# A change to a kernel

A Trainium2 kernel in raw Bass. Each change is traced through the code before it is run; then its result is given, and at the end why.

## The inputs

From the reference program:

~~~python
D_MODEL = 1024
BATCH = 1
SEQ = 512
DEPTH = 1
RET_HEADS = 4
RET_QK_DIM = 128
RET_V_DIM = 256
MLSTM_HEADS = 4
MLSTM_QK_DIM = 128
MLSTM_V_DIM = 256
CONV_WIDTH = 4
CHUNK = 128
ROPE_BASE = 10000.0
N_GROUPS = 4
EXPERTS_PER_GROUP = 8
N_EXPERTS = N_GROUPS * EXPERTS_PER_GROUP
TOP_K = 2
D_EXPERT = 512
MOE_BLOCK = 128
NORM_EPS = 1e-6
RET_QK = RET_HEADS * RET_QK_DIM
RET_V = RET_HEADS * RET_V_DIM
M_QK = MLSTM_HEADS * MLSTM_QK_DIM
M_V = MLSTM_HEADS * MLSTM_V_DIM
IN_SPLITS = (RET_QK, RET_QK, RET_V, RET_V, M_QK, M_QK, M_V, M_V, MLSTM_HEADS, MLSTM_HEADS, D_MODEL, D_MODEL)
D_IN = RET_QK * 2 + RET_V * 2 + M_QK * 2 + M_V * 2 + MLSTM_HEADS * 2 + D_MODEL * 2
kernel_name = "hybrid_retention_mlstm_hmoe"
_drawn_inputs = setup_inputs
def setup_inputs(seed: int = 0) -> dict:
    key = jax.random.key(seed)
    ks = jax.random.split(key, 24)
    L, D = DEPTH, D_MODEL
    def nrm(k, shape, scale):
        return jax.random.normal(k, shape, jnp.float32) * scale
    return {
        "x": nrm(ks[0], (BATCH, SEQ, D), 1.0),
        "norm_mix_w": 1.0 + nrm(ks[1], (L, D), 0.02),
        "w_in": nrm(ks[2], (L, D, D_IN), D ** -0.5),
        "ret_gn_w": 1.0 + nrm(ks[3], (L, RET_V), 0.02),
        "w_ret_branch": nrm(ks[4], (L, RET_V, D), RET_V ** -0.5),
        "mlstm_conv_w": nrm(ks[5], (L, CONV_WIDTH, 1, 2 * M_QK), CONV_WIDTH ** -0.5),
        "mlstm_conv_b": nrm(ks[6], (L, 2 * M_QK), 0.01),
        "b_igate": nrm(ks[7], (L, MLSTM_HEADS), 0.1),
        "b_fgate": jnp.linspace(3.0, 6.0, MLSTM_HEADS, dtype=jnp.float32)[None, :] + nrm(ks[8], (L, MLSTM_HEADS), 0.1),
        "mlstm_gn_w": 1.0 + nrm(ks[9], (L, M_V), 0.02),
        "w_mlstm_branch": nrm(ks[10], (L, M_V, D), M_V ** -0.5),
        "w_out": nrm(ks[11], (L, D, D), D ** -0.5),
        "norm_ffn_w": 1.0 + nrm(ks[12], (L, D), 0.02),
        "w_group": nrm(ks[13], (L, D, N_GROUPS), D ** -0.5),
        "b_group": nrm(ks[14], (L, N_GROUPS), 0.01),
        "w_expert_router": nrm(ks[15], (L, D, N_EXPERTS), D ** -0.5),
        "b_expert_router": nrm(ks[16], (L, N_EXPERTS), 0.01),
        "w_gate": nrm(ks[17], (L, N_EXPERTS, D, D_EXPERT), D ** -0.5),
        "w_up": nrm(ks[18], (L, N_EXPERTS, D, D_EXPERT), D ** -0.5),
        "w_down": nrm(ks[19], (L, N_EXPERTS, D_EXPERT, D), D_EXPERT ** -0.5),
        "norm_final_w": 1.0 + nrm(ks[20], (D,), 0.02),
    }
def setup_inputs(seed=0):
    import zlib
    import numpy as np
    out = dict(_drawn_inputs(seed))
    spreads = {}
    factors = {'ret_gn_w': 16.858,
     'mlstm_conv_b': 4.263,
     'b_igate': 64.0,
     'mlstm_gn_w': 10.724,
     'b_group': 16.979,
     'b_expert_router': 14.912,
     'norm_final_w': 8.726,
     'norm_ffn_w': 5.019}
    for name, (base, spread) in spreads.items():
        noise = np.random.default_rng([zlib.crc32(name.encode()), seed]).standard_normal(out[name].shape)
        drawn = base * np.exp(spread * noise) if base else spread * noise
        out[name] = jnp.asarray(drawn.astype(out[name].dtype))
    for name, factor in factors.items():
        out[name] = (out[name] * factor).astype(out[name].dtype)
    return out
~~~

## The kernel

This version passes the check below. Parts that the changes do not touch are left out, as marked.

~~~python
import concourse.bass as bass
from concourse import mybir
from contextlib import ExitStack
F32 = mybir.dt.float32
F32R = mybir.dt.float32r
F16 = mybir.dt.float16
I32 = mybir.dt.int32
ALU = mybir.AluOpType
ACT = mybir.ActivationFunctionType
AX = mybir.AxisListType
P = 128
T = 512
D = 1024
TT = T // P
KD = D // P
H = 4
DK = 128
DV = 256
DA = DV + 1
NE, NG, EG = 32, 4, 8
FE = 512
KF = FE // P
CAP = 64
ROUNDS = T // CAP
EPS = 1e-6
BIG = 1e30
NO_TOKEN = 1024
KB = 1024
C_RQ, C_RK, C_RV, C_RG = 0, 512, 1024, 2048
C_MQ, C_MK, C_MV, C_MO = 3072, 3584, 4096, 5120
C_IF, C_GR, C_GM = 6144, 6152, 7176
B_RQ, B_RK, B_MQ, B_MK, B_RV, B_MV, B_RG, B_GR, B_GM, B_MO, B_WR, B_WM, B_WO = 0, 1, 2, 3, 4, 6, 8, 10, 12, 14, 16, 18, 20
BLOCKS = 22
IN_COLS = [C_RQ, C_RK, C_MQ, C_MK, C_RV, C_RV + 512, C_MV, C_MV + 512, C_RG, C_RG + 512,
           C_GR, C_GR + 512, C_GM, C_GM + 512, C_MO, C_MO + 512]
CHANNEL_MAJOR = {B_MQ, B_MK, B_GR, B_GR + 1, B_GM, B_GM + 1, B_WR, B_WR + 1, B_WM, B_WM + 1}
RING = 4
FAST = (B_MV, B_GR, B_RG, B_GM, B_MO)
F0 = B_MV
U_11, U_21, U_T1, U_22, U_T2, U_T3, U_T4 = range(7)
PRODUCTS = 7
FAST_ENTRIES = 2 * PRODUCTS * len(FAST)
FAST_HALVES = FAST_ENTRIES
ENTRIES = 4 * (BLOCKS - 2 * len(FAST)) + FAST_ENTRIES
# ... lines 45 to 51 stand in the diff
DECAY_EXPS = (10, 11, 12, 13)
QUERIES = (12, 13, 15, 20)
HALF = P // 2
LEAD = RING - 1
WAKE = 22
MIX_RAW = 3
MOE_RAW = 22
PAIRS = NE // 2
PAIR_CHUNKS = 12
R_CHUNKS = PAIR_CHUNKS * PAIRS
GUEST = 4
K_KDEC = 0
K_TOK = K_KDEC + H
K_LIMIT = K_TOK + TT
K_IDENT = 16
K_RMASK = K_IDENT + P
K_NOTYET = K_RMASK + H * P
K_BEFORE = K_NOTYET + P
K_QDEC = K_BEFORE + P
K_COS = K_QDEC + H * P
K_SIN = K_COS + TT * 64
K_SLOT = K_SIN + TT * 64
K_PRIO = K_SLOT + CAP
K_SELH = K_PRIO + NE
K_END = K_SELH + H * P
K_ROW = K_END
K_ALL = K_ROW + T
GAMMA = [1.0 - 2.0 ** (-5.0 - h) for h in range(H)]
def hybrid_block(nc, x, norm_mix_w, w_in, ret_gn_w, w_ret, conv_w, conv_b, b_i, b_f, mlstm_gn_w, w_mlstm, w_out,
                 norm_ffn_w, w_group, b_group, w_router, b_router, w_gate, w_up, w_down, norm_final_w, consts, out):
    ctx = ExitStack()
    with ctx:
        base = -(-nc.sbuf_base // 64) * 64
        def at(name, kib, shape, dt=F32):
            return nc.alloc_sbuf_tensor_at(name, shape, dt, offset=base + int(kib * KB))
        def sem(name):
            return ctx.enter_context(nc.semaphore(name))
        TOP = 206.8125
        hTh = at("hTh", 0, [P, KD, T], F32R)
        hTl = at("hTl", 16, [P, KD, T], F32R)
        mixTh = at("mixTh", 0, [P, KD, T], F32R)
        mixTl = at("mixTl", 16, [P, KD, T], F32R)
        rqn = at("rqn", 32, [P, TT, 512])
        rqT = at("rqT", 40, [P, H, T])
        rkT = at("rkT", 48, [P, H, T])
        rkn = at("rkn", 56, [P, TT, 512])
        dT = at("dT", 48, [P, H, T])
        Cst = at("Cst", 40, [P, H, DA])
        retTh = at("retTh", 32, [P, KD, T], F32R)
        retTl = at("retTl", 48, [P, KD, T], F32R)
        mrgTh = at("mrgTh", 32, [P, KD, T], F32R)
        mrgTl = at("mrgTl", 48, [P, KD, T], F32R)
        rvo = at("rvo", 64, [P, TT, D])
        msg = at("msg", 40, [P, 4, 512])
        convx = [at(f"convx{s}", k, [P, 4, 3 + T]) for s, k in enumerate((80, 128))]
        rtmp = at("rtmp", 88.25, [P, 2, 512])
        Rst = at("Rst", 88.25, [P, H, DV])
        csg = at("csg", 92.25, [P, T])
        selh = at("selh", 92.25, [H, H * P])
        rsg = [at(f"rsg{s}", k, [P, 512]) for s, k in enumerate((194 + K_QDEC * 4 / KB, 194 + K_COS * 4 / KB, 194 + K_RMASK * 4 / KB, 44.0625))]
        first21 = at("first21", TOP, [P, 4, 256], F32R)
        first21f = at("first21f", TOP + 4, [P, 4, 256])
        first21l = at("first21l", TOP + 4, [P, 4, 256], F32R)
        second = at("second", TOP + 8, [P, 4, 256], F32R)
        secondf = at("secondf", TOP + 12, [P, 4, 256])
        secondl = at("secondl", TOP + 12, [P, 4, 256], F32R)
        fourth = at("fourth", 32, [P, 4, 256], F32R)
        fourthf = at("fourthf", 36, [P, 4, 256])
        fourthl = at("fourthl", 36, [P, 4, 256], F32R)
        thirdf = at("thirdf", 194 + K_QDEC * 4 / KB, [P, 4, 256])
        mrg = at("mrg", 80, [P, KD, T])
        raw_moe = [at(f"raw_moe{s}", k, [P, 4, 512]) for s, k in
                   enumerate([64, 72, 0, 8, 16, 24, 80, 88, 144.0625, 152.0625, 104, 120, TOP, TOP + 8, 32, 40, 48, 56, 96, 112, 194.5625, 186.0625])]
        wh = at("wh", 96, [P, RING, 2, 512], F32R)
        wl = at("wl", 112, [P, RING, 2, 512], F32R)
        xt = at("xt", 128, [P, TT, D])
        mva = at("mva", 128, [P, TT, H, DA])
        x2 = at("x2", 128, [P, TT, D])
        raw_mix = [at(f"raw_mix{s}", k, [P, 4, 512]) for s, k in enumerate((144.0625, 152.0625, 160.0625, 56))]
        raw_first = at("raw_first", 80, [P, 4, 512])
# ... lines 132 to 200 left out
        rsq = small("rsq", [P, DV])
# ... lines 202 to 231 left out
        conv_a, conv_v, conv_s, mqk_ok, wq_ok = (sem(n) for n in (
# ... lines 233 to 339 left out
        def home(p, i, j, s):
            if FAST[p] in (B_GR, B_GM):
                return gate_home(mrg if FAST[p] == B_GR else sgm, i, j, s)
            if FAST[p] == B_MV:
                return mva[:, 2 * i + s, 2 * j:2 * j + 2, 0:DV]
# ... lines 345 to 502 left out
        def _(pe):
# ... lines 504 to 554 left out
            def ret_products(i):
                c, h = ret_step(i)
                cs, hv = slice(c * P, (c + 1) * P), slice(h * DV, (h + 1) * DV)
                pe.wait_ge(r_st, i + 1)
                m = nc.tensor.matmul(cb[:, i % 2, P:P + DV], st[:, i % 2, :], rvo[:, c, hv], start=True, stop=c == 0)
                if i >= 2:
                    pe.wait_ge(r_R, states_by(i - 2))
                if c > 0:
                    m = nc.tensor.matmul(cb[:, i % 2, P:P + DV], rqT[:, h, cs], Rst[:, h, :], start=False, stop=True)
                if c < TT - 1:
                    m = nc.tensor.matmul(cb[:, 2 + i % 2, 0:DV], rkn[:, c, h * P:(h + 1) * P], rvo[:, c, hv], start=True, stop=True)
                m.then_inc(r_o, 1)
            def ml_scores(i):
                c, h = divmod(i, 4)
                cs = slice(c * P, (c + 1) * P)
                if i == 0:
                    pe.wait_ge(r_out, 16)
                    pe.wait_ge(r_R, 12)
                    pe.wait_ge(mqk_ok, 8)
# ... lines 574 to 580 left out
            def ml_products(c, h):
                i, cs = 4 * c + h, slice(c * P, (c + 1) * P)
                pe.wait_ge(m_st, i + 1)
                m = nc.tensor.matmul(cb[:, i % 2, P:P + DA], st[:, i % 2, :], mva[:, c, h, :], start=True, stop=c == 0)
                if c > 0:
                    pe.wait_ge(m_C, i - 3)
                    pe.wait_ge(wq_ok, H)
                    m = nc.tensor.matmul(cb[:, i % 2, P:P + DA], gbc[:, h, cs], Cst[:, h, :], start=False, stop=True)
                if c < TT - 1:
                    pe.wait_ge(m_wk, i + 1)
                    m = nc.tensor.matmul(cb[:, 2 + i % 2, P:P + DA], wk[:, i % 2, :], mva[:, c, h, :], start=True, stop=True)
                m.then_inc(m_o, 1)
            def turn_out(n):
# ... lines 594 to 601 left out
                for t in range(TT):
                    m = turn(cb[:, n % 4, t * P:(t + 1) * P],
                             rvo[:, t, k * P:(k + 1) * P] if n < KD else mva[:, t, k // 2, (k % 2) * P:(k % 2 + 1) * P])
# ... lines 605 to 933 left out
        def _(act):
# ... lines 935 to 987 left out
            def ret_output(i):
# ... lines 989 to 992 left out
                nc.scalar.activation(rsq[:, :], cb[:, i % 2, P:P + DV], ACT.Square, accum_out=ssq[:, 4 * c + h:4 * c + h + 1])
                nc.scalar.activation(rvo[:, c, h * DV:(h + 1) * DV], cb[:, i % 2, P:P + DV], ACT.Copy).then_inc(r_out, 1)
            def ml_output(i):
                c, h = divmod(i, 4)
                act.wait_ge(m_rc, i + 1)
                nc.scalar.activation(mva[:, c, h, 0:DV], cb[:, i % 2, P:P + DV], ACT.Copy, scale=rden[:, i % 2:i % 2 + 1]).then_inc(m_h, 1)
# ... lines 999 to 1012 left out
            def ml_squares(n):
                h, t = (2, 0)[n // TT], n % TT
                act.wait_ge(mo_v, ((4, 4, 6, 6), (2, 2, 8, 8))[n // TT][t])
                for a in range(2):
                    m = nc.scalar.activation(rsq[:, :], mva[:, t, h + a, 0:DV], ACT.Square, accum_out=ssq[:, 4 * (h + a) + t:4 * (h + a) + t + 1])
# ... lines 1018 to 1049 left out
            def block_of(b):
# ... lines 1051 to 1054 left out
                for j in range(4):
# ... lines 1056 to 1069 left out
                    if b in (B_MQ + 1, B_MK + 1):
# ... lines 1071 to 1077 left out
                        if n < 4:
                            nc.scalar.activation(dst[:, j, :], dst[:, j, :], ACT.Silu).then_inc(mqk_ok, 1)
                        else:
                            act.wait_ge(mqk_ok, n)
# ... lines 1082 to 1245 left out
        def _(dve):
# ... lines 1247 to 1303 left out
            def ret_state(i):
# ... lines 1305 to 1308 left out
                if c == 0:
                    V.tensor_copy(Rst[:, h, :], cb[:, 2 + i % 2, 0:DV]).then_inc(r_R, 1)
                else:
                    V.scalar_tensor_tensor(Rst[:, h, :], Rst[:, h, :], GAMMA[h] ** P, cb[:, 2 + i % 2, 0:DV], ALU.mult, ALU.add).then_inc(r_R, 1)
# ... lines 1313 to 1316 left out
            def ml_state(i):
# ... lines 1318 to 1321 left out
                den, tmp = cb[:, i % 2, P + DV:P + DA], rden[:, i % 2:i % 2 + 1]
# ... lines 1323 to 1325 left out
                if c == 0:
                    V.tensor_copy(Cst[:, h, :], cb[:, 2 + i % 2, P:P + DA]).then_inc(m_C, 1)
                elif c < TT - 1:
                    V.scalar_tensor_tensor(Cst[:, h, :], Cst[:, h, :], gex[:, 2, i:i + 1], cb[:, 2 + i % 2, P:P + DA], ALU.mult, ALU.add).then_inc(m_C, 1)
# ... lines 1330 to 1387 left out
            def ret_gated(k):
# ... lines 1389 to 1395 left out
                for a in range(2):
                    hv, n = rvo[:, t, (2 * j + a) * DV:(2 * j + a + 1) * DV], 4 * t + 2 * j + a
                    m = V.scalar_tensor_tensor(hv, hv, rret[:, n:n + 1], home(p, i, j, s)[:, a * DV:(a + 1) * DV], ALU.mult, ALU.mult)
# ... lines 1399 to 1427 left out
            def ml_normed(half, n):
                dve.wait_ge(sq_ok, TT * (n + 2))
                rstd(3 + n, ssq[:, 8 * half:8 * half + 8], 8, DV)
                for t in range(TT):
                    for a in range(2):
                        hv = mva[:, t, 2 * half + a, 0:DV]
                        m = V.tensor_scalar(hv, hv, stat[:, 2, 4 * a + t:4 * a + t + 1], None, ALU.mult)
                m.then_inc(hm_ok, 1)
            def block_of(b):
# ... lines 1437 to 1451 left out
                for j in range(4):
# ... lines 1453 to 1475 left out
                    if b in (B_MQ + 1, B_MK + 1):
# ... lines 1477 to 1484 left out
                        if n >= 4:
                            dve.wait_ge(conv_s, n - 3)
                            V.scalar_tensor_tensor(dst, dst, DK ** -0.5, csg[:, :], ALU.mult, ALU.mult).then_inc(mqk_ok, 1)
# ... lines 1488 to 1505 left out
            def queries(j):
                if j == 0:
                    dve.wait_ge(mqk_ok, 8)
# ... lines 1509 to 1524 left out
            def ml_gated(i, j, s):
# ... lines 1526 to 1529 left out
                hv = mva[:, 2 * i + s, 2 * j:2 * j + 2, 0:DV]
                V.tensor_tensor(hv, hv, home(len(FAST) - 1, i, j, s).rearrange("p (h v) -> p h v", h=2), ALU.mult).then_inc(mo_v, 1)
            def fast_half(p, u, s):
# ... lines 1533 to 1556 left out
                if x == 11:
                    dve.wait_ge(r_out, 16)
                    variance(ssq[:, :], 16, DV)
# ... lines 1560 to 1573 left out
                if x - 2 * PRODUCTS * FAST.index(B_RG) in GATINGS:
                    ret_gated(GATINGS.index(x - 2 * PRODUCTS * FAST.index(B_RG)))
# ... lines 1576 to 1727 left out
            tables(0)
            dve.wait_ge(br_in, 144)
            most = dve.value_load(cnt[0:1, 0:1], min_val=0, max_val=T)
            with dve.Fori(1, ROUNDS, 1) as r:
                with dve.If(most > r * CAP):
                    all_pairs(r - 1)
                    add(r * PAIRS - 1, range(8))
                    tables(r)
            extra = dve.value_load(cnt[0:1, 1:2], min_val=0, max_val=ROUNDS - 1)
            all_pairs(extra)
            for g in range(4):
                t, c = divmod(g, 2)
                dve.wait_ge(fc_ps, g + 1)
                part = x2[:, t, c * 512:(c + 1) * 512]
                V.tensor_tensor(part, part, final_banks(t)[:, c, :], ALU.add).then_inc(fadd, 1)
            def scaled(t, src, cols):
                V.scalar_tensor_tensor(x2[:, t, cols], src, stat[:, 2, t:t + 1], wfin[:, cols], ALU.mult, ALU.mult).then_inc(fin_ok, 1)
            dve.wait_ge(sq_ok, 4 * TT + 1)
            variance(ssq[:, 0:1], 1, D)
            inverse_root(6, 1)
            dve.wait_ge(sq_ok, 4 * TT + 2)
            variance(ssq[:, 1:2], 1, D, 1)
            dve.wait_ge(wf_in, 16)
            scaled(0, x2[:, 0, :], slice(0, D))
            inverse_root(7, 1, 1)
            dve.wait_ge(sq_ok, 4 * TT + 4)
            variance(ssq[:, 2:4], 2, D, 2)
            scaled(1, x2[:, 1, :], slice(0, D))
            inverse_root(8, 2, 2)
            scaled(2, final_banks(2).rearrange("p c n -> p (c n)"), slice(0, D))
            for c in range(2):
                scaled(3, final_banks(3)[:, c, :], slice(512 * c, 512 * (c + 1)))
        @block.gpsimd
        def _(pool):
            pool.memset(onesq[:, :], 1.0).then_inc(zero_ok, 1)
            pool.wait_ge(hTl_ok, 2 * KD)
            pool.memset(wgh[:, :, :].bitcast(F32), 0.0).then_inc(zero_ok, 1)
            pool.memset(convx[0][:, :, 0:3], 0.0)
            pool.memset(convx[1][:, :, 0:3], 0.0).then_inc(zero_ok, 1)
            chain = [0]
            def own(ins):
                chain[0] += 1
                ins.then_inc(p_own, 1)
                pool.wait_ge(p_own, chain[0])
            def rotate(t, src, done):
                if done:
                    pool.wait_ge(rope_ok, done)
                xx = src[:, t, :].rearrange("p (h a d) -> p h a d", h=H, a=2)
                cos = kc[:, K_COS + 64 * t:K_COS + 64 * (t + 1)].unsqueeze(1)
                sin = kc[:, K_SIN + 64 * t:K_SIN + 64 * (t + 1)].unsqueeze(1).to_broadcast([P, H, 64])
                a_ = rtmp[:, 0, :].rearrange("p (h a d) -> p h a d", h=H, a=2)
                b_ = rtmp[:, 1, :].rearrange("p (h a d) -> p h a d", h=H, a=2)
                nc.gpsimd.tensor_tensor(rtmp[:, 0, :].rearrange("p (g d) -> p g d", d=64), src[:, t, :].rearrange("p (g d) -> p g d", d=64),
                                cos.to_broadcast([P, 2 * H, 64]), ALU.mult)
                nc.gpsimd.tensor_tensor(b_[:, :, 0, :], xx[:, :, 1, :], sin, ALU.mult)
                own(nc.gpsimd.tensor_tensor(b_[:, :, 1, :], xx[:, :, 0, :], sin, ALU.mult))
                nc.gpsimd.tensor_tensor(xx[:, :, 0, :], a_[:, :, 0, :], b_[:, :, 0, :], ALU.subtract)
                last = nc.gpsimd.tensor_tensor(xx[:, :, 1, :], a_[:, :, 1, :], b_[:, :, 1, :], ALU.add)
                return last
            pool.wait_ge(c_in, 48)
            for t in range(TT):
                pool.wait_ge(free[t], B_RQ + 1)
                rotate(t, rqn, t).then_inc(rope_ok, 1)
            for t in range(TT):
                pool.wait_ge(free[t], B_RK + 1)
                own(rotate(t, rkn, TT + t))
                kk = rkn[:, t, :].rearrange("p (h d) -> p h d", h=H)
                nc.gpsimd.tensor_tensor(kk, kk, kc[:, K_KDEC:K_KDEC + H].unsqueeze(2).to_broadcast([P, H, DK]), ALU.mult).then_inc(rope_ok, 1)
            pool.wait_ge(grow_ok, 1)
            pool.dma_start(g_dram[0], grow[:, 4, :]).then_inc(gd_out, 16)
            pool.wait_ge(gd_out, 16)
            pool.dma_start(gbc[:, :, :], g_dram.to_broadcast([P, H, T])).then_inc(gb_in, 16)
            G = nc.gpsimd
            lower, upper = slice(0, 256), slice(256, 512)
            low, high = slice(0, 4), slice(4, KD)
            def combined(dst, first, terms):
                for n, (term, op) in enumerate(terms):
                    for k in range(4):
                        m = G.tensor_tensor(dst[:, k, :], (dst if n else first)[:, k, :], term[:, k, :].bitcast(F32), op)
                    if n < len(terms) - 1:
# ... lines 1808 to 1815 stand in the diff
            combined(secondf, first21f, ((hTh[:, low, lower], ALU.subtract), (hTl[:, low, lower], ALU.subtract)))
            pool.wait_ge(rope_ok, 2 * TT + 2)
# ... lines 1818 to 1823 stand in the diff
                pool.wait_ge(sum_ok, 6 * p + 2)
                for v in range(2):
                    pool.wait_ge(gd_out, 16 + 16 * (2 * p + v))
                    pool.dma_start(raw_mix[role(p, U_T3)][:, 2 * v:2 * v + 2, :],
                                   w_in[0][512 + 256 * v:768 + 256 * v, c0:c0 + 512].rearrange("(k p) n -> p k n", p=P),
                                   accum_op=ALU.add).then_inc(gd_out, 16)
            pool.wait_ge(st_in, 16 * TT)
            pool.wait_ge(zero_ok, 4)
            def gather(N, n, copies=0, first=False):
                if not first:
                    pool.wait_ge(xT_ps, N * 2)
                pool.sem_inc(past, 1)
                if isinstance(n, int):
                    column = tok_tab[:, n:n + 1]
                else:
                    pool.tensor_copy(tok_now[:, :], tok_tab[:, bass.ds(n, 1)]).then_inc(tok_c, 1)
                    pool.wait_ge(tok_c, copies)
                    pool.sem_inc(past, 1)
                    column = tok_now[:, 0:1]
                pool.indirect_dma_start(xg[:, :], None, x_dram, bass.IndirectOffsetOnAxis(ap=column, axis=0),
                                        bounds_check=T - 1, oob_is_err=False).then_inc(gat, 16)
            def columns(N, n, first=False):
                if not first:
                    pool.wait_ge(yl_ok, N * 2)
                pool.sem_inc(past, 1)
                col = slice(n, n + 1) if isinstance(n, int) else bass.ds(n, 1)
                pool.tensor_copy(now[:, :].unsqueeze(1), slot_tab[:, col, :]).then_inc(now_ok, 1)
            def first_gather(r):
                pool.wait_ge(tab_ok, r + 1)
                gather(r * PAIRS, 0, first=True)
            def all_pairs(r):
                N0 = r * PAIRS
                gather(N0 + 1, 1)
                pool.wait_ge(wt_ok, r + 1)
                columns(N0, 0, first=True)
                with pool.Fori(0, PAIRS - 2, 1) as i:
                    gather(N0 + i + 2, i + 2, r * (PAIRS - 2) + i + 1)
                    columns(N0 + i + 1, i + 1)
                columns(N0 + (PAIRS - 1), PAIRS - 1)
            first_gather(0)
            pool.wait_ge(cnt_ok, 1)
            most = pool.value_load(cnt[0:1, 0:1], min_val=0, max_val=T)
            with pool.Fori(1, ROUNDS, 1) as r:
                with pool.If(most > r * CAP):
                    all_pairs(r - 1)
                    first_gather(r)
            pool.wait_ge(cnt_ok, 2)
            extra = pool.value_load(cnt[0:1, 1:2], min_val=0, max_val=ROUNDS - 1)
            all_pairs(extra)
            pool.wait_ge(y_f[0], extra * (2 * PAIRS) + 2 * PAIRS)
            pool.sem_inc(past, 1)
            pool.dma_start(wfin[:, :], norm_final_w.rearrange("(a d) -> a d", a=1).to_broadcast([P, D])).then_inc(wf_in, 16)
def constants():
    import numpy as np
    f = np.float32
    k = np.zeros((P, K_ALL), f)
    m, l = np.arange(P)[:, None], np.arange(P)[None, :]
    k[:, K_IDENT:K_IDENT + P] = m == l
    for h in range(H):
        g = GAMMA[h]
        k[:, K_RMASK + h * P:K_RMASK + (h + 1) * P] = (m <= l) * f(g ** -float(P))
        k[h, K_SELH + h * P:K_SELH + (h + 1) * P] = 1
        k[:, K_QDEC + h * P:K_QDEC + (h + 1) * P] = (g ** (l + 1.0)).astype(f)
        k[:, K_KDEC + h] = (g ** (P - 1.0 - m[:, 0]) * DK ** -0.5).astype(f)
    k[:, K_NOTYET:K_NOTYET + P] = np.where(m > l, f(BIG), f(0))
    k[:, K_BEFORE:K_BEFORE + P] = m < l
    freq = (f(1.0) / (f(10000.0) ** (np.arange(0, DK, 2, dtype=f) / f(DK)))).astype(f)
    ang = np.arange(T, dtype=f)[:, None] * freq[None, :]
    for t in range(TT):
        k[:, K_COS + 64 * t:K_COS + 64 * (t + 1)] = np.cos(ang[t * P:(t + 1) * P])
        k[:, K_SIN + 64 * t:K_SIN + 64 * (t + 1)] = np.sin(ang[t * P:(t + 1) * P])
        k[:, K_TOK + t] = np.arange(P) + t * P - NO_TOKEN
    k[:, K_SLOT:K_SLOT + CAP] = np.arange(CAP)
    k[:, K_PRIO:K_PRIO + NE] = NE - np.arange(NE)
    k[:, K_LIMIT:K_LIMIT + ROUNDS - 1] = CAP * np.arange(1, ROUNDS)
    k[:, K_ROW:K_ROW + T] = np.arange(T)
    return k
_INS = ['x', 'norm_mix_w', 'w_in', 'ret_gn_w', 'w_ret_branch', 'mlstm_conv_w', 'mlstm_conv_b', 'b_igate', 'b_fgate',
        'mlstm_gn_w', 'w_mlstm_branch', 'w_out', 'norm_ffn_w', 'w_group', 'b_group', 'w_expert_router',
        'b_expert_router', 'w_gate', 'w_up', 'w_down', 'norm_final_w']
# ... lines 1904 to 1920 left out
~~~

## The check

Each version is built for the chip and then run in the instruction-level simulator with its race detector on. The run must end, and the outputs must be finite and agree with the reference within bounds. A version can fail by a data race, a semaphore race, a deadlock, NaN or inf, wrong values, a read of memory that it has not written, or a refusal by the build. The simulator fills memory that was never written with NaN and refuses most reads of bytes that still belong to an earlier tile.

## Change 1, to the kernel above

~~~diff
--- before.py
+++ after.py
@@ -45,7 +45,7 @@
 TURNS = {(4, 4, 1): (0,), (4, 5, 0): (1,), (4, 5, 1): (2,), (4, 6, 0): (3,), (B_WR, 0): (4, 5), (B_WR, 1): (6, 7),
          (B_WR, 3): (8, 9), (B_WR + 1, 0): (10, 11), (B_WR + 1, 1): (12, 13), (B_WR + 1, 2): (14, 15)}
 SUMS = (2, 3, 7, 8)
-GATINGS = (5, 6, 10, 12, 15, 19, 20, 24)
+GATINGS = (5, 6, 11, 12, 15, 19, 20, 24)
 ATTENTION = [17 + (23 * i + 7) // 15 for i in range(16)]
 ML_FIRST = ATTENTION[0]
 DECAYS = (9, 10, 11, 12)
@@ -1808,8 +1808,6 @@
                         own(m)
                 m.then_inc(rope_ok, 1)
             pool.wait_ge(rqT_ok, TT)
-            pool.wait_ge(mqk_ok, 8)
-            pool.memset(mva[:, :, :, DV:DA], 1.0)
             combined(first21f, hTh[:, low, upper].bitcast(F32),
                      ((hTh[:, high, upper], ALU.subtract), (hTl[:, low, upper], ALU.add), (hTl[:, high, upper], ALU.subtract)))
             pool.wait_ge(rope_ok, 2 * TT + 1)
@@ -1818,6 +1816,8 @@
             combined(fourthf, secondf, ((hTh[:, high, lower], ALU.add), (hTl[:, high, lower], ALU.add)))
             combined(thirdf, hTh[:, low, lower].bitcast(F32),
                      ((hTh[:, low, upper], ALU.subtract), (hTl[:, low, lower], ALU.add), (hTl[:, low, upper], ALU.subtract)))
+            pool.wait_ge(mqk_ok, 8)
+            pool.memset(mva[:, :, :, DV:DA], 1.0)
             for p in range(len(FAST)):
                 c0 = IN_COLS[FAST[p] + 1]
                 pool.wait_ge(*fast_landed(p, U_T3))
~~~

### Trace

1. The diff, hunk by hunk.
 - Hunk 1: `GATINGS` entry 2 goes from 10 to 11. It places `ret_gated(2)` on DVE, which touches `rvo`, `rret` and a home of block B_RG.
 - Hunk 2: `pool.wait_ge(mqk_ok, 8)` and `pool.memset(mva[:, :, :, DV:DA], 1.0)` are removed from before `combined(first21f, ...)`.
 - Hunk 3: the same two lines are added after `combined(thirdf, ...)`, before the loop of accumulating DMAs. `mva` lies at 128 KiB.

2. `GATINGS`. The old list is 5, 6, 10, 12, 15, 19, 20, 24 and the new one 5, 6, 11, 12, 15, 19, 20, 24. It still has eight distinct, increasing entries, so `GATINGS.index(...)` yields each k from 0 to 7 once and in order. B_RG is index 2 of `FAST`, so k = 2 moves from x = 38 to x = 39. Could a reuse of a home now wait on a gating that DVE itself has not reached? The waits of `ret_gated`, and the lines of the ACT evacuation and of the B_RG branch of `home`, are left out. The first turns keyed by block are `(4, 4, 1)`, in block 4, after all of block 2. No printed line shows a fault here; the slot waits remain unseen.

3. Does the combining work lose protection when `mqk_ok` is waited for later? `combined(first21f, ...)` writes from TOP + 4 = 210.8125 KiB, above the constants (194 + 2032·4/1024 = 201.94). `fourthf` takes 36 to 40, inside `rqn` (32 to 40), and `pool.wait_ge(rqT_ok, TT)` still stands ahead. `thirdf` starts at column 912 and spans 4 KiB, columns 912 to 1936: exactly QDEC, COS and SIN. COS and SIN are read by Pool's own rotations, which end at `rope_ok` 8, and Pool's waits for `rope_ok` 9 and 10 stand ahead of `thirdf`. The last QDEC reader is in left-out lines, and `rqT_ok` is the printed gate near it. `convx` (80 to 88.05 and 128 to 136.05) and `csg` (92.25) are touched by none of these. This closes as far as printed.

4. Is the memset still late enough? `mva` covers `convx[1]`. The last readers there are the conv halves, which end in `.then_inc(mqk_ok, 1)`, and the wait for 8 travels with the memset. It does not write too early.

5. Who reads column 256 of `mva`? `ml_products` takes `mva[:, c, h, :]`, 257 columns, for i = 0 through 15. For i = 0 it waits `m_st >= 1` and `m_wk >= 1`. `ml_scores(0)` waits `r_out 16`, `r_R 12` and `mqk_ok 8`. `mqk_ok` is what the memset itself waits for, so it gives PE no order after the memset. `m_st` and `m_wk` announce other tiles.

6. What carried the memset's completion before? It has no `then_inc`. Next on Pool came `combined(first21f, ...)`: its `own(m)` steps raise `p_own`, and `m.then_inc(rope_ok, 1)` raises `rope_ok` to 9 (2·TT + 1). `secondf` gives 10, and `fourthf` and `thirdf` give 11 and 12. These are Pool compute instructions behind the memset on every partition, so their increments stood for it, and the fast products built from those tiles carried it on to PE.

7. What carries it now? All four `rope_ok` increments precede the memset. After it come `fast_landed`, `sum_ok` and `gd_out` waits, then `pool.dma_start(... accum_op=ALU.add).then_inc(gd_out, 16)`, ten times. No Pool compute instruction with an increment follows until the expert phase: `tensor_copy(now...)` raises `now_ok` far behind attention.

8. Could `gd_out` stand for the memset? The B_MV values in `mva` need the U_T3 product, whose raw data receives this DMA, so PE plausibly follows `gd_out` 32 and 48. That increment is posted by the SDMA engines for the DMA's own data. The Trainium skill's GPSIMD page says consecutive Pool instructions are no barrier between the Q7 cores, and its DMA page has a pair of cores building the descriptors. Nothing on those pages says that cores 2 to 7 have left the memset when the descriptors go out. The DMA touches `raw_mix`, not `mva`, and there is no `p_own` wait between. The kernel itself waits on `tok_c` before a DMA that needs a Pool write. So `gd_out` does not prove that the memset is complete.

9. Other carriers: `zero_ok` at 4 is waited for by Pool after the loop, and its printed Pool increments come before. `sem_inc(past, 1)` runs on the sequencer and by itself signals no completion. Neither closes the question of step 8.

10. Weighing. The waits all have producers, so no hang shows. The memset would very probably land long before PE reads, so values and written memory look right. What is missing is an ordering edge from the memset of `mva[..., 256]` on Pool to the matmul reads in `ml_products`, which the race detector should report on any schedule unless it takes a Pool DMA issue as ordered behind earlier Pool compute. That reading, and the unseen slot waits of step 2, are the doubts. The forecast is a data race on the ones column of `mva`.

Verdict before the run: it fails with a data race (chance of passing: 36 in 100).

### Result

The version failed with a data race.

~~~text
RaceCondition: Single-core race (core 0)
READ(mva_111) without proper synchronization with prior op WRITE(mva_111) which is Pool instruction #96, but this READ is only synchronized with Pool instructions through #95.
Prior Instruction I-14569 :  PL Memset wait:S[mqk_ready]>=8 out=[dt.float32@mva_111_set+256:[[4112, 128], [257, 16]]] mode=Const constant=1065353216 
Current Instruction I-2772 :  PE Matmult wait:S[ml_weighted]>=1 out=[dt.float32@cb_set+128:[[2048, 128], [1, 257]]] in=[dt.float32@mva_111_set:[[4112, 128], [1, 257]], dt.float32@st_158_set:[[256, 128], [1, 128]]] start_tensor_calc=True stop_tensor_calc=True tile_size=(128, 128) tile_position=(0, 0) 
~~~

## Trying a fix

Steps 5 to 8 found this. Pool #96 is the memset at `mva` offset 256; `ml_weighted` >= 1 belongs to PE's first matmul in `ml_products(0, 0)`, into `cb` at 128. PE is ordered only through Pool #95. The memset needs its own increment, and PE a wait for it.

~~~diff
--- before.py
+++ after.py
@@ -581,4 +581,6 @@
             def ml_products(c, h):
                 i, cs = 4 * c + h, slice(c * P, (c + 1) * P)
+                if i == 0:
+                    pe.wait_ge(rope_ok, 2 * TT + 5)
                 pe.wait_ge(m_st, i + 1)
                 m = nc.tensor.matmul(cb[:, i % 2, P:P + DA], st[:, i % 2, :], mva[:, c, h, :], start=True, stop=c == 0)
@@ -1818,5 +1820,6 @@
                      ((hTh[:, low, upper], ALU.subtract), (hTl[:, low, lower], ALU.add), (hTl[:, low, upper], ALU.subtract)))
             pool.wait_ge(mqk_ok, 8)
-            pool.memset(mva[:, :, :, DV:DA], 1.0)
+            pool.wait_ge(rope_ok, 2 * TT + 4)
+            pool.memset(mva[:, :, :, DV:DA], 1.0).then_inc(rope_ok, 1)
             for p in range(len(FAST)):
                 c0 = IN_COLS[FAST[p] + 1]
~~~

`rope_ok` stands at 12 after `thirdf`; the memset makes it 13, and PE waits for 13 before any 257-column read. The Pool wait for 12 orders the new increment behind the counted ones. The memset needs only work that `ml_scores(0)` also needs, so no cycle shows. Left-out increments of `rope_ok`, or a fault from the moved `GATINGS` entry, are the remaining risks and look modest. Chance of passing: 85 in 100.

The patched version passed the check.

The pass confirms that the `rope_ok` increment on the memset and PE's wait for 13 close the race: a cure, with both moves of the change kept. The patched version was not run on a chip. Pool's wait for 12 was not tested alone and may be more order than needed. The forecast says the memset "needs only work that `ml_scores(0)` also needs"; it also follows the four `combined` calls, for which no printed line of `ml_scores` waits.

## Why change 1 failed

A Pool instruction without its own increment, and with no drain behind it, is announced only by a later Pool compute instruction whose increment the reader's chain follows. Before the change all four `combined` calls stood behind the memset, and their increments announced it. After the change all four stand before it, and no Pool compute instruction with an increment follows until the expert phase.

On a chip, not run: the GPSIMD page gives no barrier between cores, but the memset would probably land long before PE reads, so harm is unclear.

The trace in hindsight. Steps 6 to 8 decided it, and they hold. The recount holds: `rope_ok` 9, 10, 11, 12; `thirdf` on columns 912 to 1936; x from 38 to 39; ten DMAs. The message answers the doubt of step 10 as far as this kernel goes: nothing that PE follows, `gd_out` included if it is in the chain, orders the memset before the read. Steps 2 and 3 rested partly on left-out lines (slot waits, last QDEC reader); the patched version keeps the `GATINGS` change and the late memset and passes, so the simulator finds no fault there. Step 6's path from `rope_ok` to PE, and step 8's from `gd_out`, were guesses about unseen waits. The original kernel's pass agrees with the first, and so does the message: PE is ordered after Pool #95, while the memset, #96, comes directly after `thirdf`. The waits that carry this order are still not printed. The patched version does not test that path, since PE now waits for `rope_ok` itself.

To carry over. When an instruction without its own increment is moved down a Pool queue, find the next Pool compute instruction after it that increments a semaphore the reader's chain follows; a later Pool DMA's increment does not stand for it when no covering Pool wait or drain lies between the two. Where there is none, give the instruction its own increment and the reader a wait for it.
